# A change to a kernel

A Trainium2 kernel in raw Bass. Each change is traced through the code before it is run; then its result is given, and at the end why.

## The inputs

From the reference program:

~~~python
D_MODEL = 1024
BATCH = 1
SEQ = 512
DEPTH = 2
CHUNK = 64
N_META = 16
N_MIXERS = 2
D_FF = 4 * D_MODEL
EPS = 1e-6
M_HEADS = 8
M_DQK = D_MODEL // (2 * M_HEADS)
M_DV = D_MODEL // M_HEADS
M_QK = M_HEADS * M_DQK
M_V = M_HEADS * M_DV
M_IN = 2 * M_QK + 2 * M_V + 2 * M_HEADS
M_CHUNK = 64
A_HEADS = 8
A_DH = D_MODEL // (2 * A_HEADS)
A_DV = 2 * A_DH
Q_BLOCK = 128
SUBLN_EPS = 1e-5
N_MLSTM = (DEPTH + 1) // 2
N_DIFF = DEPTH // 2
kernel_name = "hybrid_mlstm_diffattn_stream_encoder"
_drawn_inputs = setup_inputs
def setup_inputs(seed: int = 0) -> dict:
    key = jax.random.key(seed)
    ks = jax.random.split(key, 16)
    nrm = jax.random.normal
    f32 = jnp.float32
    x = nrm(ks[0], (BATCH, SEQ, D_MODEL), f32)
    meta_tokens = nrm(ks[1], (N_META, D_MODEL), f32)
    norm_gains = 1.0 + 0.02 * nrm(ks[2], (DEPTH, 2, D_MODEL), f32)
    mlstm_w_in = nrm(ks[3], (N_MLSTM, D_MODEL, M_IN), f32) * D_MODEL ** -0.5
    ig_bias = 0.1 * nrm(ks[4], (N_MLSTM, M_HEADS), f32)
    fg_bias = jnp.linspace(3.0, 6.0, M_HEADS, dtype=f32)[None, :] + 0.1 * nrm(ks[5], (N_MLSTM, M_HEADS), f32)
    mlstm_b_gate = jnp.concatenate([ig_bias, fg_bias], axis=-1)
    mlstm_head_gain = 1.0 + 0.02 * nrm(ks[6], (N_MLSTM, M_V), f32)
    mlstm_w_out = nrm(ks[7], (N_MLSTM, M_V, D_MODEL), f32) * M_V ** -0.5
    diff_w_in = nrm(ks[8], (N_DIFF, D_MODEL, 3 * D_MODEL), f32) * D_MODEL ** -0.5
    diff_lambda = 0.1 * nrm(ks[9], (N_DIFF, 4, A_DH), f32)
    diff_head_gain = 1.0 + 0.02 * nrm(ks[10], (N_DIFF, A_HEADS * A_DV), f32)
    diff_w_out = nrm(ks[11], (N_DIFF, A_HEADS * A_DV, D_MODEL), f32) * (A_HEADS * A_DV) ** -0.5
    mlp_w_up = nrm(ks[12], (DEPTH, D_MODEL, D_FF), f32) * D_MODEL ** -0.5
    mlp_w_down = nrm(ks[13], (DEPTH, D_FF, D_MODEL), f32) * D_FF ** -0.5
    final_gain = 1.0 + 0.02 * nrm(ks[14], (D_MODEL,), f32)
    return {"x": x, "meta_tokens": meta_tokens, "norm_gains": norm_gains,
            "mlstm_w_in": mlstm_w_in, "mlstm_b_gate": mlstm_b_gate,
            "mlstm_head_gain": mlstm_head_gain, "mlstm_w_out": mlstm_w_out,
            "diff_w_in": diff_w_in, "diff_lambda": diff_lambda,
            "diff_head_gain": diff_head_gain, "diff_w_out": diff_w_out,
            "mlp_w_up": mlp_w_up, "mlp_w_down": mlp_w_down, "final_gain": final_gain}
def setup_inputs(seed=0):
    import zlib
    import numpy as np
    out = dict(_drawn_inputs(seed))
    spreads = {}
    factors = {'mlstm_head_gain': 5.08, 'diff_lambda': 8.0, 'diff_head_gain': 7.245, 'final_gain': 2.853}
    for name, (base, spread) in spreads.items():
        noise = np.random.default_rng([zlib.crc32(name.encode()), seed]).standard_normal(out[name].shape)
        drawn = base * np.exp(spread * noise) if base else spread * noise
        out[name] = __import__('jax').numpy.asarray(drawn.astype(out[name].dtype))
    for name, factor in factors.items():
        out[name] = (out[name] * factor).astype(out[name].dtype)
    return out
~~~

## The kernel

This version passes the check below. Parts that the changes do not touch are left out, as marked.

~~~python
from contextlib import ExitStack
import math
import concourse.bass as bass
from concourse import mybir
ALU = mybir.AluOpType
ACT = mybir.ActivationFunctionType
AX = mybir.AxisListType
F32 = mybir.dt.float32
F32R = mybir.dt.float32r
BF16 = mybir.dt.bfloat16
ds = bass.ds
P = 128
D = 1024
NMETA = 16
X = 512
T = NMETA + X
HALF = T // 2
CB = D // P
# ... lines 19 to 63 left out
ALL = [(0, HALF), (HALF, HALF)]
SEQ = [(NMETA, X)]
# ... lines 66 to 84 left out
def wait(eng, sem, value):
    if not isinstance(value, int) or value > 0:
        eng.wait_ge(sem, value)
# ... lines 88 to 98 left out
def program(nc, a, out):
    with ExitStack() as ctx:
        cursor = [(nc.sbuf_base + 63) // 64 * 64]
        limit = nc.sbuf_usable_end
        def place(name, shape, dt, where, end):
            size = 2 if dt == BF16 else 4
            for n in shape[1:]:
                size *= n
            size = (size + 31) // 32 * 32
            assert where[0] + size <= end, (name, where[0] + size - end)
            t = nc.alloc_sbuf_tensor_at(name, shape, dt, offset=where[0])
            where[0] += size
            return t
# ... lines 112 to 115 left out
        yh = new("yh", [P, CB, T], F32R)
        yl = new("yl", [P, CB, T], F32R)
# ... lines 118 to 125 left out
        tbuf = new("tbuf", [P, T])
        abuf_at = cursor[0]
        abuf = new("abuf", [P, T])
# ... lines 129 to 134 left out
        gains = new("gains", [P, 56])
# ... lines 136 to 138 left out
        bias_f = new("bias_f", [64, 1])
        stat = new("stat", [P, 2, 8])
        lam = new("lam", [P, 8])
        ucol = new("ucol", [P, 5, HEADS])
        arena = cursor[0]
        w0 = [arena]
        xin = place("xin", [P, 4, D], F32, w0, limit)
# ... lines 146 to 151 stand in the diff
        dmat = place("dmat", [P, DW], F32, w0, limit)
        phi, plo = (place(n, [P, DW], F32R, w0, limit) for n in ("phi", "plo"))
        dsum_at = w0[0]
        dsum = place("dsum", [P, T], F32, w0, limit)
        dsl = place("dsl", [P, T], F32R, [dsum_at], limit)
        dsh = place("dsh", [P, T], F32R, w0, limit)
        ks, qhs, qls, vh, vl, of, mbc, nmbc = (
# ... lines 159 to 162 left out
        w0 = [arena]
# ... lines 164 to 175 left out
        tb = [tbuf, place("tbuf1", [P, T], F32, w0, limit)]
        ab = [abuf, place("abuf1", [P, T], F32, w0, limit)]
# ... lines 178 to 180 left out
        w0 = [a_at]
# ... lines 182 to 188 left out
        w0 = [arena]
# ... lines 190 to 213 left out
        es = [[place("e00", [P, T], F32, w0, limit), place("e01", [P, T], F32, w0, limit)],
              [tbuf, place("e11", [P, T], F32, w0, limit)]]
        zf = place("zf", [P, X], F32, w0, limit)
        sqh1 = place("sqh1", [P, X], F32R, w0, limit)
        sql1 = place("sql1", [P, X], F32R, [abuf_at + 4 * NMETA], limit)
        hg = place("hg", [P, CB, X], F32, [y_at], y_end)
        fin = place("fin", [P, 4, D], F32, [arena], limit)
        ps = ctx.enter_context(nc.psum_tensor("ps", [P, 8, 512], F32))
        gate_rows = nc.dram_tensor("gate_rows", [2 * HEADS, T], F32).ap()
        def sem(name):
            return ctx.enter_context(nc.semaphore(name))
        def sems(names):
            return [sem(n) for n in names.split()]
        raw_in = [sem(f"raw_in{i}") for i in range(RAW)]
        mrow_in = [sem(f"mrow_in{i}") for i in range(2)]
        nrow_in = [sem(f"nrow_in{i}") for i in range(2)]
# ... lines 230 to 236 stand in the diff
        sqa_done, ah_done, a_ready = sems("sqa_done ah_done a_ready")
        m_raw = [sem(f"m_raw{i}") for i in range(RAW)]
        m_hi, m_lo, s_made, m_done, c_done, m_relu, m_evac = sems("m_hi m_lo s_made m_done c_done m_relu m_evac")
        yn_done, t_made, th_done, tl_done, y2_hi, y2_lo, t1_done = sems("yn_done t_made th_done tl_done y2_hi y2_lo t1_done")
        gate_mm, gate_dve, gate_act, u_t, ucol_rd = sems("gate_mm gate_dve gate_act u_t ucol_rd")
        sq_hi, sq_lo, sq_hi1, sq_lo1 = sems("sq_hi sq_lo sq_hi1 sq_lo1")
        p_done, ph_done, vh_done, vl_done = sems("p_done ph_done vh_done vl_done")
        stack_hi, stack_lo, v_t, dexp, dready, emn_done = sems(
            "stack_hi stack_lo v_t dexp dready emn_done")
        s_done, p_ready, pv_done, den_done, num_rd, den_sq, x_rd, ssq_done, t_rd = sems(
            "s_done p_ready pv_done den_done num_rd den_sq x_rd ssq_done t_rd")
        dsum_first, dsum_done, dsh_done, dsl_done = sems("dsum_first dsum_done dsh_done dsl_done")
        lsig, w_done, hln_done, e_done, rs_rd, z_mul, zh_rd, z_ready = sems(
# ... lines 250 to 253 left out
        qhi_done, qlo_done, khi_done, klo_done, v_t1, vt_rd1, meta_t, meta_rd = sems(
            "qhi_done qlo_done khi_done klo_done v_t1 vt_rd1 meta_t meta_rd")
        pv_done1, pv_rd1, ssq_done1, hln_done1, rs_rd1, z_mul1, zh_rd1 = sems(
# ... lines 257 to 260 left out
        rden_rd, e1_rd, attn_rd, at_t, at_rd, atl_rd = sems("rden_rd e1_rd attn_rd at_t at_rd atl_rd")
        mask_base, mask_half, mask_made, qm_done, vtl_rd1, metal_rd, vm_rd1, vm_dup, meta_dup = sems(
            "mask_base mask_half mask_made qm_done vtl_rd1 metal_rd vm_rd1 vm_dup meta_dup")
        lam_dve, lam_act = sems("lam_dve lam_act")
        hg_done, fsum, fln, frs, fmul_act, fmul_dve = sems("hg_done fsum fln frs fmul_act fmul_dve")
# ... lines 266 to 275 left out
        def tokens(t, spans):
            return halves(t) if len(spans) == 2 else t[:, NMETA:T]
        def mlp_shape(layer):
            return (0, HALF) if layer == 0 else (NMETA, X // 2)
# ... lines 280 to 304 left out
        def _(sp):
# ... lines 306 to 314 left out
            def load(slot, src, split=None):
                if split is not None:
                    sp.wait_ge(split_lo, split)
                sp.dma_start(raw[:, slot, :, :], src).then_inc(raw_in[slot], 16)
            def load_unit(slot, src, split):
                sp.wait_ge(split_lo, split)
# ... lines 321 to 324 left out
            def head0(h, split):
                for j in range(3):
                    if split is not None:
                        sp.wait_ge(split_lo, split + j)
# ... lines 329 to 375 left out
        def _(pool):
# ... lines 377 to 389 left out
            for c in range(1, CB):
                pool.wait_ge(sq_done, c + 1)
                wait(pool, acc_done, c if c > 1 else 0)
                nc.gpsimd.tensor_tensor(acc[:, :], abuf[:, :] if c == 1 else acc[:, :], (abuf, tbuf)[c % 2][:, :],
                                        ALU.add).then_inc(acc_done, 2 if c == 1 else 1)
# ... lines 395 to 401 left out
            def m_row(n, p):
                pool.dma_start(mbc[p][:, :], gate_rows[ds(n, 1), :].broadcast_to([P, T])).then_inc(mrow_in[p], 16)
            def nm_row(n, p):
                pool.dma_start(nmbc[p][:, :], gate_rows[ds(n + HEADS, 1), :].broadcast_to([P, T])).then_inc(nrow_in[p], 16)
# ... lines 406 to 425 left out
            pool.dma_start(lamv[:, :, :], a["diff_lambda"][0:1].broadcast_to([P, 4, DQK])).then_inc(lamv_in, 16)
# ... lines 427 to 434 left out
            nc.gpsimd.affine_select(out=kmask[0:64, :], in_=kmask[0:64, :], compare_op=ALU.is_ge, fill=0.0,
                                    base=-NMETA - 64, pattern=[[1, T]], channel_multiplier=-P).then_inc(mask_base, 1)
# ... lines 437 to 439 left out
            nc.gpsimd.affine_select(out=kmask[0:64, :], in_=kmask[0:64, :], compare_op=ALU.is_ge, fill=0.0,
                                    base=NMETA + P - 1, pattern=[[-1, T]], channel_multiplier=P).then_inc(mask_base, 1)
# ... lines 442 to 451 left out
            with pool.Fori(0, HEADS) as i:
                pool.wait_ge(sq_hi1, i + 1)
                nc.gpsimd.tensor_tensor(sql1[:, :], abuf[:, NMETA:T], sqh1[:, :].bitcast(F32),
                                        ALU.subtract).then_inc(sq_lo1, 1)
        @block.scalar
        def _(act):
            def copy(o, i, scale=1.0):
                return nc.scalar.activation(o, i, ACT.Copy, scale=scale)
            def split(u, k, layer):
                if k % 2 == 0:
                    o = u - (U_OUT0, U_OUT1)[layer]
                    act.wait_ge(raw_in[k // 2], 32 * layer + 16 + 16 * (o == 6) if k == 2 else 16 * layer + 16)
                wait(act, unit_done, u - RING + 1)
                copy(wh[:, k, :, :], raw[:, k // 2, :, P * (k % 2):P * (k % 2) + P]).then_inc(split_hi, 1)
            def split_unit(u, j, layer, head):
                act.wait_ge(unit_in[j], head * 16 + (CAME[layer][j] + 1) * 16)
                if layer == 0 and j == 0:
                    act.wait_ge(half_in, head * 16 + 16)
                wait(act, unit_done, u - 2)
                copy(wh[:, j, :, :], raw[:, j // 2, :, P * (j % 2):P * (j % 2) + P]).then_inc(split_hi, 1)
# ... lines 472 to 480 stand in the diff
                nc.scalar.activation(tokens(rb[:, :], spans), src, ACT.Ln, bias=eps_d[:, 0:1], scale=1.0 / D).then_inc(ln_done, 1)
                act.wait_ge(ln_done, n + 1)
                nc.scalar.activation(tokens(rb[:, :], spans), tokens(rb[:, :], spans), ACT.Exp, scale=-0.5).then_inc(rb_ready, 1)
            nc.scalar.preload_act_table_set("natural_log_exp_and_others")
            act.dma_start(gain_rows[:, :], a["norm_gains"].rearrange("l n (c p) -> (l n c) p", p=P)).then_inc(gains_in, 16)
            act.dma_start(meta_in[:, :], a["meta_tokens"]).then_inc(meta_come, 16)
            for n, (name, first) in enumerate((("mlstm_head_gain", "l"), ("diff_head_gain", "l"), ("final_gain", ""))):
                src = a[name].rearrange("l (c p) -> (l c) p" if first else "(c p) -> c p", p=P)
                act.dma_start(more_rows[8 * n:8 * n + 8, :], src).then_inc(more_in, 16)
            act.wait_ge(meta_t0, 1)
            copy(h[:, :, 0:NMETA], ps[:, 7, 0:P].rearrange("p (c t) -> p c t", t=NMETA)).then_inc(hm_rd, 1)
            act.wait_ge(hm_rd, 1)
# ... lines 493 to 499 stand in the diff
            norm_factor(0, ALL, 4)
            fg = slice(FG_ROW, FG_ROW + HEADS)
            act.wait_ge(gate_dve, 2)
            nc.scalar.activation(gabs[fg, :], gx[fg, :], ACT.Abs).then_inc(gate_act, 1)
            act.wait_ge(gate_act, 1)
            nc.scalar.activation(gexp[fg, :], gabs[fg, :], ACT.Exp, scale=-1.0).then_inc(gate_act, 1)
# ... lines 506 to 518 left out
            def step0(hd, par, pair):
                n1, nxt = hd + 1, exists(hd + 1)
                first = isinstance(hd, int) and hd < 0
                if exists(hd):
                    wait(act, pv_done, hd)
                    for n, (c0, c1) in enumerate(P_CUTS):
                        act.wait_ge(p_done, hd * len(P_CUTS) + (n + 1))
                        rows = 16 if c0 == D_FULL else P
                        copy(phi[0:rows, c0:c1], dmat[0:rows, c0:c1]).then_inc(ph_done, 1)
                if nxt and not first:
                    split_unit(n1 * 3 + 2, 2, 0, n1)
                if exists(hd):
                    act.wait_ge(dsum_done, hd + 1)
                    copy(dsh[:, :], dsum[:, :]).then_inc(dsh_done, 1)
                if exists(hd):
                    act.wait_ge(evac, hd * 3 + 3)
                    wait(act, w_done, hd)
                    nc.scalar.activation(tbuf[:, :], of[par][:, :], ACT.Abs).then_inc(lsig, 1)
                    act.wait_ge(lsig, hd * 3 + 1)
                    nc.scalar.activation(tbuf[:, :], tbuf[:, :], ACT.Exp, scale=-1.0).then_inc(lsig, 1)
                    act.wait_ge(lsig, hd * 3 + 2)
                    nc.scalar.activation(tbuf[:, :], tbuf[:, :], ACT.Ln, bias=1.0).then_inc(lsig, 1)
                if nxt:
                    act.wait_ge(evac, n1 * 3 + 1)
                    wait(act, s_done, hd)
                    copy(ks[1 - par][0:64, :], qkf[64:128, :])
                    copy(qhs[1 - par][0:64, :], qkf[0:64, :])
                    copy(qhs[1 - par][64:128, :], qkf[0:64, :]).then_inc(stack_hi, 1)
                    if first:
                        act.wait_ge(u_t, 1)
                        copy(ucol[:, 0:4, :], ps[:, B_SUM, 0:32].rearrange("p (s g) -> p s g", s=4))
                        copy(ucol[0:16, 4, :], ps[0:16, B_SUM, 32:40])
                        copy(gains[:, 32:56], ps[:, B_SUM, 64:88]).then_inc(ucol_rd, 1)
                elif exists(hd):
                    act.wait_ge(unit_done, U_OUT0)
                    split(U_OUT0 + 2, 2, 0)
                    split(U_OUT0 + 3, 3, 0)
                if exists(hd):
# ... lines 557 to 559 left out
                    for b, t0, t1 in ((B_ND, 0, QSPLIT), (B_ND + 1, QSPLIT, T)):
                        copy(nf[:, t0:t1], ps[:, b, 0:t1 - t0], gains[:, ds(hd + 32, 1)])
                        last = nc.scalar.activation(abuf[:, t0:t1], ps[:, b, 0:t1 - t0], ACT.Square)
                    last.then_inc(num_rd, 1)
                    act.wait_ge(num_rd, hd + 1)
                    copy(sqh[:, :], abuf[:, :]).then_inc(sq_hi, 1)
                if nxt and not first:
                    decays(n1, par, pair)
                if exists(hd):
                    act.wait_ge(den_done, hd + 1)
                    nc.scalar.activation(acc[:, 0:QSPLIT], ps[:, B_ND, 0:QSPLIT], ACT.Square)
                    nc.scalar.activation(acc[:, QSPLIT:T], ps[:, B_ND + 1, 0:T - QSPLIT], ACT.Square).then_inc(den_sq, 1)
# ... lines 572 to 581 left out
                if nxt:
                    act.wait_ge(v_t, n1 + 1)
                    wait(act, pv_done, hd)
                    copy(vh[1 - par][:, 0:4, :], ps[:, B_ND, :].rearrange("p (s e) -> p s e", e=P))
                    copy(vh[1 - par][0:16, 4, :], ps[0:16, B_ND + 1, 0:P]).then_inc(vh_done, 1)
# ... lines 587 to 591 left out
                if exists(hd):
                    act.wait_ge(z_mul, hd + 1)
                    copy(ah[:, ds(hd, 1), :].rearrange("p o t -> p (o t)"), nf[:, :]).then_inc(zh_rd, 1)
            heads_loop(act, 1, step0, tail=0)
            def plain_hi(layer, i, m):
# ... lines 597 to 601 left out
                copy(hi[1 - i % 2][:, slots(i, m), :], raw[:, i % 2, :, P * m:P * m + P]).then_inc(m_hi, 1)
            def out_product(layer, base, n, spans):
                for k in range(8):
                    if k < 4:
                        split(base + k + 4, k, layer)
# ... lines 607 to 609 left out
                    norm_prep(n, k, spans)
            def base_h(n):
                return 8 * (n - 1)
            def mlp(layer, spans):
# ... lines 614 to 616 left out
                def form_hi(i, group):
# ... lines 618 to 620 left out
                    copy(hi[1 - i % 2][:, rows, :], lof[1 - i % 2][:, rows, :]).then_inc(m_hi, 1)
                def natural_hi(i, both):
                    act.wait_ge(m_raw[i % 2], 16 * (PAIRS // 2 * layer + i // 2 + 1))
                    act.wait_ge(m_done, items + last_use(i, "A12" if both else "A22"))
                    if both:
                        copy(hi[1 - i % 2][:, 0:8, :], raw[:, i % 2, :, 0:P]).then_inc(m_hi, 1)
                    else:
                        copy(hi[1 - i % 2][:, 24:28, :], raw[:, i % 2, 4:8, P:2 * P]).then_inc(m_hi, 1)
                def snap(i):
                    act.wait_ge(m_done, items + DONE[i, "A11"])
                    wait(act, c_done, 7 * (ranks + RANK[i] - 1) - 7 + SUMS["U2"])
                    copy(t1[:, 0:w], ps[:, bank_of(i, "A11"), 0:w]).then_inc(t1_done, 1)
# ... lines 633 to 636 left out
                def squares(i, m):
# ... lines 638 to 644 left out
                    nc.scalar.activation(ab[m][:, t0:T], tb[m][:, t0:T], ACT.Square).then_inc(sqa_done, 1)
                    nc.scalar.activation(ah[:, k, t0:T], tb[m][:, t0:T], ACT.Square).then_inc(ah_done, 1)
                def last_down(i, m):
# ... lines 648 to 651 left out
                    else:
                        wait(act, acc_done, 32 + k)
                        nc.scalar.activation(abuf[:, NMETA:T], h[:, k, NMETA:T], ACT.Square).then_inc(sq_done, 1)
                        copy(hg[:, k, :], h[:, k, NMETA:T], gains[:, 48 + k:49 + k]).then_inc(hg_done, 1)
# ... lines 656 to 660 left out
                def scaled_hi(q):
                    act.wait_ge(yn_done, 8 * layer + 8)
                    act.wait_ge(m_done, items + DONE[3, 1])
                    copy(yh[:, 2 * q:2 * q + 2, t0:T], yn[q][:, :, t0:T]).then_inc(y2_hi, 1)
                def forms_hi(n):
                    act.wait_ge(t_made, 8 * layer + 2 * n + 2)
                    f = (0, 2, 1, 3)[n]
                    copy(th[:, f, :, 0:w], tf[:, f, :, 0:w]).then_inc(th_done, 1)
# ... lines 669 to 709 left out
            out_product(0, U_OUT0, 1, ALL)
            act.wait_ge(lam_dve, 2)
            nc.scalar.activation(lam[:, 2:4], lam[:, 0:2], ACT.Exp).then_inc(lam_act, 1)
            mlp(0, ALL)
            act.wait_ge(m_done, N_DONE)
            split_unit(U_IN1 + 2, 2, 1, 0)
            norm_factor(2, ALL)
            def scores(n, i, c):
# ... lines 718 to 720 left out
                w = NMETA + P * (i + 1)
# ... lines 722 to 727 left out
            def turned(hd, n, i):
# ... lines 729 to 731 left out
                copy(ath[:, 0:i + 1, P * i:P * (i + 1)],
                     ps[:, B_TR1, 0:P * (i + 1)].rearrange("p (s t) -> p s t", t=P)).then_inc(at_rd, 1)
            def keys_hi(par, c):
                b0, b1 = 64 * c, 64 - 64 * c
                k = kf1[b0:b0 + 64, :]
                copy(khm[1 - par][c][b0:b0 + 64, :], k)
                copy(klh[1 - par][c][b1:b1 + 64, :], k).then_inc(khi_done, 1)
            def step1(hd, par, pair):
# ... lines 740 to 745 left out
                if exists(hd):
                    act.wait_ge(v_t1, hd + 1)
                    copy(vth1[par][:, :, :], ps[:, B_TR1, :].rearrange("p (s e) -> p s e", e=P)).then_inc(vt_rd1, 1)
                    copy(vmeta[par][0:16, :], ps[0:16, B_TR1 + 1, 0:P]).then_inc(vm_rd1, 1)
                    act.wait_ge(vm_rd1, hd + 1)
                    copy(vmeta[par][32:48, :], vmeta[par][0:16, :].bitcast(F32)).then_inc(vm_dup, 1)
                    if exists(n1):
                        split_unit(n1 * 3 + (U_IN1 + 2), 2, 1, n1)
                    else:
                        act.wait_ge(unit_done, U_OUT1)
                        split(U_OUT1 + 2, 2, 1)
                if exists(hd - 1):
                    act.wait_ge(meta_t, hd)
                    copy(att_meta[0:16, :], ps[0:NMETA, B_TR1, :]).then_inc(meta_rd, 1)
                    act.wait_ge(meta_rd, hd)
                    copy(att_meta[64:80, :], att_meta[0:16, :].bitcast(F32)).then_inc(meta_dup, 1)
# ... lines 762 to 764 left out
                if exists(hd - 1):
                    act.wait_ge(pv_done1, hd)
                    wait(act, z_ready, hd + (HEADS - 1))
                    copy(zf[:, :], ps[:, B_PV1, :], gains[:, ds(hd + 39, 1)])
                    nc.scalar.activation(abuf[:, NMETA:T], ps[:, B_PV1, :], ACT.Square).then_inc(pv_rd1, 1)
                    act.wait_ge(pv_rd1, hd)
                    copy(sqh1[:, :], abuf[:, NMETA:T]).then_inc(sq_hi1, 1)
                if exists(hd):
                    turned(hd, hd * 4, 0)
                if exists(n1):
                    act.wait_ge(evac, n1 * 3 + (U_IN1 + 1))
                    wait(act, sc_done[1], hd * 4)
                    for c in range(2):
                        b0 = 64 * c
                        last = copy(qst[1 - par][c][b0:b0 + 64, :], qf1[b0:b0 + 64, NMETA:T], SCORE_SCALE)
# ... lines 780 to 784 left out
                if exists(n1):
                    for c in range(2):
                        b0 = 64 * c
                        last = copy(qm[1 - par][c][b0:b0 + 64, :], qf1[b0:b0 + 64, NMETA:T], SCORE_SCALE)
                    last.then_inc(qm_done, 1)
                    split_unit(n1 * 3 + (U_IN1 + 3), 0, 1, n1 + 1)
                elif exists(hd):
                    split(U_OUT1 + 3, 3, 1)
# ... lines 793 to 801 left out
                if exists(hd - 1):
                    act.wait_ge(ssq_done1, hd)
                    nc.scalar.activation(acc[:, NMETA:T], ps[:, B_PV1, :], ACT.Ln, bias=eps_s[:, 0:1]).then_inc(hln_done1, 1)
                    act.wait_ge(hln_done1, hd)
                    nc.scalar.activation(acc[:, NMETA:T], acc[:, NMETA:T], ACT.Exp, scale=-0.5).then_inc(rs_rd1, 1)
                if exists(n1):
                    split_unit(n1 * 3 + (U_IN1 + 4), 1, 1, n1 + 1)
                if exists(hd - 1):
                    act.wait_ge(z_mul1, hd)
                    copy(ah[:, ds(hd - 1, 1), NMETA:T].rearrange("p o t -> p (o t)"), zf[:, :]).then_inc(zh_rd1, 1)
# ... lines 812 to 819 left out
            for i in range(4):
                act.wait_ge(out_t[0], i + 1)
                copy(fin[:, i, 0:X], ps[:, OUT_BANKS[i][0], :], lam[:, i:i + 1]).then_inc(fmul_act, 1)
        @block.vector
        def _(dve):
            V = nc.vector
            def split(u, k):
                dve.wait_ge(split_hi, u + 1)
                V.tensor_tensor(wl[:, k, :, :], raw[:, k // 2, :, P * (k % 2):P * (k % 2) + P],
                                wh[:, k, :, :].bitcast(F32), ALU.subtract).then_inc(split_lo, 1)
            def norm_prep(n, b, spans):
                t0 = spans[0][0]
                dve.wait_ge(yh_done, 8 * n + b + 1)
                V.scalar_tensor_tensor(yl[:, b, t0:T], h[:, b, t0:T], gains[:, 8 * n + b:8 * n + b + 1],
                                       yh[:, b, t0:T].bitcast(F32), ALU.mult, ALU.subtract).then_inc(y_ready, 1)
                dve.wait_ge(sq_done, 8 * n + b + 1)
                if b == 0:
                    V.tensor_copy(acc[:, t0:T], abuf[:, t0:T]).then_inc(acc_done, 1)
                else:
                    dve.wait_ge(acc_done, 8 * n + b)
                    V.tensor_tensor(acc[:, t0:T], acc[:, t0:T], abuf[:, t0:T], ALU.add).then_inc(acc_done, 1)
            def scaled(u, k, spans, dest, src=None):
                dve.wait_ge(unit_done, u + 1)
                V.tensor_tensor(tokens(dest, spans), src or banks(k, spans), tokens(rb[:, :], spans), ALU.mult).then_inc(evac, 1)
            dve.wait_ge(gain_t, 1)
            V.tensor_copy(gains[:, 0:32], ps[:, 6, 0:32]).then_inc(gain_rd, 1)
            def x_out(c):
# ... lines 847 to 852 stand in the diff
            V.tensor_copy(gwh[:, :, 0:HEADS], graw[:, :, 0:HEADS])
            V.tensor_copy(gwh[:, :, FG_ROW:FG_ROW + HEADS], graw[:, :, HEADS:2 * HEADS]).then_inc(gwh_done, 1)
            dve.wait_ge(gwh_done, 1)
# ... lines 856 to 869 stand in the diff
            dve.wait_ge(gate_mm, 1)
            V.tensor_tensor(halves(gx[fg, :]), ps[fg, 6:8, 0:HALF], halves(rb[fg, :]), ALU.mult).then_inc(gate_dve, 1)
            dve.wait_ge(gate_dve, 1)
            V.tensor_scalar(gx[fg, :], gx[fg, :], bias_f[fg, 0:1], None, ALU.add).then_inc(gate_dve, 1)
            V.tensor_tensor(halves(gi[:, :]), ps[ig, 6:8, 0:HALF], halves(rb[ig, :]), ALU.mult).then_inc(gate_dve, 1)
            dve.wait_ge(gate_dve, 3)
            V.tensor_scalar(gi[:, :], gi[:, :], bias_i[:, 0:1], None, ALU.add).then_inc(gate_dve, 1)
            dve.wait_ge(gate_act, 3)
            V.scalar_tensor_tensor(glf[ig, :], gx[fg, :], 0.0, gln[fg, :], ALU.min, ALU.subtract).then_inc(gate_dve, 1)
            dve.wait_ge(gate_dve, 5)
            dve.wait_ge(consts, 6)
            V.tensor_tensor_scan(gb[:, :], gone[ig, :], glf[ig, :], 0.0, ALU.mult, ALU.add).then_inc(gate_dve, 1)
            dve.wait_ge(gate_dve, 6)
            V.tensor_tensor(gu[:, :], gi[:, :], gb[:, :], ALU.subtract).then_inc(gate_dve, 1)
# ... lines 884 to 888 left out
            V.tensor_scalar(gnm[:, :], gnm[:, :], -1.0, NM_MAX, ALU.mult, ALU.min).then_inc(gate_dve, 1)
# ... lines 890 to 904 left out
            def step0(hd, par, pair):
                n1, nxt = hd + 1, exists(hd + 1)
                first = isinstance(hd, int) and hd < 0
                if exists(hd):
# ... lines 909 to 911 left out
                    for n, (b, w, c0) in enumerate(P_BANKS):
                        ins = V.scalar_tensor_tensor(dm[:, c0:c0 + w], ps[:, b, 0:w], SCORE_SCALE, dm[:, c0:c0 + w],
                                                     ALU.mult, ALU.mult)
                        if n in (1, 3):
                            ins.then_inc(p_done, 1)
                    V.scalar_tensor_tensor(dm[0:16, D_FULL:DW], ps[0:16, B_S0 + 3, 272:288], SCORE_SCALE,
                                           dm[0:16, D_FULL:DW], ALU.mult, ALU.mult).then_inc(p_done, 1)
                    wait(dve, pv_done, hd)
                    for n, (c0, c1) in enumerate(P_CUTS):
                        rows = 16 if c0 == D_FULL else P
                        dve.wait_ge(ph_done, hd * len(P_CUTS) + (n + 1))
                        last = V.tensor_tensor(plo[0:rows, c0:c1], dm[0:rows, c0:c1],
                                               phi[0:rows, c0:c1].bitcast(F32), ALU.subtract)
                    last.then_inc(p_ready, 1)
                    column_sums(hd)
                    if nxt:
                        scaled(n1 * 3, 0, ALL, qkf[:, :])
                        split(n1 * 3 + 2, 2)
                    dve.wait_ge(dsh_done, hd + 1)
                    V.tensor_tensor(dsl[:, :], dsum[:, :], dsh[:, :].bitcast(F32), ALU.subtract).then_inc(dsl_done, 1)
                    dve.wait_ge(lsig, hd * 3 + 3)
                    V.scalar_tensor_tensor(of[par][:, :], of[par][:, :], 0.0, tbuf[:, :], ALU.min, ALU.subtract).then_inc(w_done, 1)
                if nxt:
                    if first:
                        scaled(0, 0, ALL, qkf[:, :])
                        scaled(1, 1, ALL, vf0[:, :])
                        scaled(2, 0, ALL, of[0][:, :], ps[:, 4:6, 0:HALF])
                    dve.wait_ge(stack_hi, n1 + 1)
                    q, k = qkf[0:64, :], qkf[64:128, :]
                    V.tensor_tensor(ks[1 - par][64:128, :], k, ks[1 - par][0:64, :].bitcast(F32), ALU.subtract)
                    V.tensor_tensor(qls[1 - par][0:64, :], q, qhs[1 - par][0:64, :].bitcast(F32),
                                    ALU.subtract).then_inc(stack_lo, 1)
                if exists(hd):
                    dve.wait_ge(sq_hi, hd + 1)
                    V.tensor_tensor(sql[:, :], abuf[:, :], sqh[:, :].bitcast(F32), ALU.subtract).then_inc(sq_lo, 1)
                if nxt and not first:
                    wait(dve, v_t, n1)
                    scaled(n1 * 3 + 1, 1, ALL, vf0[:, :])
# ... lines 950 to 953 left out
                if nxt:
                    split(n1 * 3 + 3, 0)
                elif exists(hd):
                    split(U_OUT0 + 2, 2)
                    split(U_OUT0 + 3, 3)
                if exists(hd):
                    dve.wait_ge(ssq_done, hd + 1)
                    dve.wait_ge(x_rd, hd + 1)
                    V.scalar_tensor_tensor(acc[:, 0:QSPLIT], acc[:, 0:QSPLIT], EPS, ps[:, B_ND, 0:QSPLIT],
                                           ALU.mult, ALU.add)
                    V.scalar_tensor_tensor(acc[:, QSPLIT:T], acc[:, QSPLIT:T], EPS, ps[:, B_ND + 1, 0:T - QSPLIT],
                                           ALU.mult, ALU.add).then_inc(t_rd, 1)
                if nxt and not first:
                    split(n1 * 3 + 4, 1)
                if exists(hd):
                    dve.wait_ge(hln_done, hd + 1)
                    dve.wait_ge(w_done, hd + 1)
                    V.scalar_tensor_tensor(acc[:, :], acc[:, :], -0.5, of[par][:, :], ALU.mult, ALU.add).then_inc(e_done, 1)
                if nxt and not first:
                    scaled(n1 * 3 + 2, 0, ALL, of[1 - par][:, :])
                if first:
                    dve.wait_ge(ucol_rd, 1)
                    split(4, 1)
                if exists(hd):
                    dve.wait_ge(rs_rd, hd + 1)
                    V.tensor_tensor(nf[:, :], nf[:, :], acc[:, :], ALU.mult).then_inc(z_mul, 1)
                if nxt:
                    dve.wait_ge(vh_done, n1 + 1)
                    V.tensor_tensor(vl[1 - par][:, 0:4, :], ps[:, B_ND, :].rearrange("p (s e) -> p s e", e=P),
                                    vh[1 - par][:, 0:4, :].bitcast(F32), ALU.subtract)
                    V.tensor_tensor(vl[1 - par][0:16, 4, :], ps[0:16, B_ND + 1, 0:P],
                                    vh[1 - par][0:16, 4, :].bitcast(F32), ALU.subtract).then_inc(vl_done, 1)
                if exists(hd):
                    dve.wait_ge(zh_rd, hd + 1)
                    V.tensor_tensor(blk(al, hd), nf[:, :], blk(ah, hd).bitcast(F32), ALU.subtract).then_inc(z_ready, 1)
# ... lines 989 to 996 left out
            def plain_lo(layer, i, m):
                dve.wait_ge(m_hi, layer * N_READY + READY[i, m])
                V.tensor_tensor(lo[1 - i % 2][:, slots(i, m), :], raw[:, i % 2, :, P * m:P * m + P],
                                hi[1 - i % 2][:, slots(i, m), :].bitcast(F32), ALU.subtract).then_inc(m_lo, 1)
            def out_product(layer, base, n, spans):
                for k in range(8):
                    residual(base + k, k, k, spans, ready=n, src=ps[:, 2 * (k % 4):2 * (k % 4) + 2, 0:HALF] if n == 1 else None)
                    if k < 4:
                        split(base + k + 4, k)
                    elif k < 6:
                        plain_lo(layer, 0, k - 4)
                    norm_prep(n, k, spans)
            def mlp(layer, spans):
# ... lines 1010 to 1012 left out
                gain = lambda kb: gains[:, 8 * norm + kb:8 * norm + kb + 1]
                def form(i, name, after):
# ... lines 1015 to 1018 left out
                    x, y, op = {"S1": (a21, a22, ALU.add), "S3": (a11, a21, ALU.subtract),
                                "S2": (f[:, 16:20, :], a11, ALU.subtract), "S4": (a12, f[:, 8:12, :], ALU.subtract)}[name]
# ... lines 1021 to 1027 left out
                def form_lo(i, group):
# ... lines 1029 to 1031 left out
                    V.tensor_tensor(lo[1 - i % 2][:, rows, :], lof[1 - i % 2][:, rows, :],
                                    hi[1 - i % 2][:, rows, :].bitcast(F32), ALU.subtract).then_inc(m_lo, 1)
                def natural_lo(i, both):
                    dve.wait_ge(m_hi, layer * N_READY + READY[i, "A1" if both else "A22"])
                    rows, src = (slice(0, 8), raw[:, i % 2, :, 0:P]) if both else (slice(24, 28), raw[:, i % 2, 4:8, P:2 * P])
                    V.tensor_tensor(lo[1 - i % 2][:, rows, :], src, hi[1 - i % 2][:, rows, :].bitcast(F32),
                                    ALU.subtract).then_inc(m_lo, 1)
# ... lines 1039 to 1073 left out
                def act_lo(i, m):
                    b, k = block_of(i, m), 2 * (i % 8) + m
                    dve.wait_ge(ah_done, b + 1)
                    V.tensor_tensor(al[:, k, t0:T], ab[m][:, t0:T], ah[:, k, t0:T].bitcast(F32), ALU.subtract).then_inc(a_ready, 1)
                def evacuate(i, m):
                    dve.wait_ge(m_done, items + DONE[i, m])
                    src = plain_out(layer, i, m)
                    if is_up(i):
# ... lines 1082 to 1084 left out
                        V.scalar_tensor_tensor(tokens(tb[m][:, :], spans), src, 0.0, tokens(rb[:, :], spans),
                                               ALU.max, ALU.mult).then_inc(m_evac, 1)
# ... lines 1087 to 1089 left out
                    if i >= PAIRS - 4:
# ... lines 1091 to 1094 left out
                        else:
                            dve.wait_ge(sq_done, 32 + k + 1)
                            if k == 0:
                                V.tensor_copy(acc[:, NMETA:T], abuf[:, NMETA:T]).then_inc(acc_done, 1)
                            else:
                                dve.wait_ge(acc_done, 32 + k)
                                V.tensor_tensor(acc[:, NMETA:T], acc[:, NMETA:T], abuf[:, NMETA:T], ALU.add).then_inc(acc_done, 1)
                def scaled_y(b0):
# ... lines 1103 to 1105 left out
                    for b in range(b0, b0 + 4):
                        V.scalar_tensor_tensor(yn[b // 2][:, b % 2, t0:T], h[:, b, t0:T], gain(b), rb[:, t0:T],
                                               ALU.mult, ALU.mult).then_inc(yn_done, 1)
                def y_forms(n):
# ... lines 1110 to 1114 left out
                    for q in range(2):
                        top, low, o = yn[q], yn[2 + q], slice(2 * q, 2 * q + 2)
                        x, y = ((top[:, :, mid:T], top[:, :, t0:mid]), (low[:, :, mid:T], top[:, :, mid:T]),
                                (low[:, :, mid:T], tf[:, 0, o, 0:w]), (low[:, :, t0:mid], tf[:, 1, o, 0:w]))[n]
                        V.tensor_tensor(tf[:, f, o, 0:w], x, y, ALU.subtract).then_inc(t_made, 1)
                def scaled_lo(q):
                    dve.wait_ge(y2_hi, 4 * layer + q + 1)
                    V.tensor_tensor(yl[:, 2 * q:2 * q + 2, t0:T], yn[q][:, :, t0:T],
                                    yh[:, 2 * q:2 * q + 2, t0:T].bitcast(F32), ALU.subtract).then_inc(y2_lo, 1)
                def forms_lo(n):
# ... lines 1125 to 1127 left out
                    V.tensor_tensor(tl[:, f, :, 0:w], tf[:, f, :, 0:w], th[:, f, :, 0:w].bitcast(F32), ALU.subtract).then_inc(tl_done, 1)
# ... lines 1129 to 1193 left out
            V.tensor_tensor(lamv[:, 2, :], lamv[:, 2, :], lamv[:, 3, :], ALU.mult).then_inc(lam_dve, 1)
# ... lines 1195 to 1197 left out
            V.scalar_tensor_tensor(lam[:, 4:5], lam[:, 3:4], -LAMBDA_INIT, lam[:, 2:3], ALU.add, ALU.subtract).then_inc(lam_dve, 1)
            V.tensor_scalar(gains[:, 40:48], gains[:, 40:48], 1.0 - LAMBDA_INIT, None, ALU.mult).then_inc(lam_dve, 1)
# ... lines 1200 to 1216 left out
            def weights(hd, n, i):
# ... lines 1218 to 1223 left out
                V.tensor_scalar(e[1][:, 0:w], e[1][:, 0:w], stat[:, i % 2, 5:6], lam[:, 4:5], ALU.mult, ALU.mult).then_inc(e1_rd, 1)
# ... lines 1225 to 1228 left out
                V.scalar_tensor_tensor(attn[:, i, 0:w], e[0][:, 0:w], stat[:, i % 2, 4:5], e[1][:, 0:w],
                                       ALU.mult, ALU.add).then_inc(attn_rd, 1)
            def keys_lo(n1, par, c):
                dve.wait_ge(khi_done, n1 * 2 + (c + 1))
                b0 = 64 * c
                V.tensor_tensor(klh[1 - par][c][b0:b0 + 64, :], kf1[b0:b0 + 64, :],
                                khm[1 - par][c][b0:b0 + 64, :].bitcast(F32), ALU.subtract).then_inc(klo_done, 1)
            def turned_lo(n, i):
                dve.wait_ge(at_rd, n + 1)
                V.tensor_tensor(atl[:, 0:i + 1, P * i:P * (i + 1)],
                                ps[:, B_TR1, 0:P * (i + 1)].rearrange("p (s t) -> p s t", t=P),
                                ath[:, 0:i + 1, P * i:P * (i + 1)].bitcast(F32), ALU.subtract).then_inc(atl_rd, 1)
            def values_lo(hd, par):
# ... lines 1242 to 1245 left out
                V.tensor_tensor(vmeta[par][64:80, :], ps[0:16, B_TR1 + 1, 0:P],
                                vmeta[par][0:16, :].bitcast(F32), ALU.subtract).then_inc(vtl_rd1, 1)
            def meta_lo(hd):
                dve.wait_ge(meta_rd, hd + 1)
                V.tensor_tensor(att_meta[32:48, :], ps[0:NMETA, B_TR1, :],
                                att_meta[0:16, :].bitcast(F32), ALU.subtract).then_inc(metal_rd, 1)
            def step1(hd, par, pair):
# ... lines 1253 to 1285 left out
                if exists(n1):
                    keys_lo(n1, par, 0)
                    split(n1 * 3 + (U_IN1 + 3), 0)
                elif exists(hd):
                    split(U_OUT1 + 3, 3)
# ... lines 1291 to 1296 left out
                if exists(hd - 1):
                    dve.wait_ge(rs_rd1, hd)
                    V.tensor_tensor(zf[:, :], zf[:, :], acc[:, NMETA:T], ALU.mult).then_inc(z_mul1, 1)
                if exists(n1):
                    wait(dve, v_t1, n1)
                    scaled(n1 * 3 + (U_IN1 + 2), 0, ALL, vf1[:, :],
# ... lines 1303 to 1306 left out
                if exists(n1):
                    split(n1 * 3 + (U_IN1 + 4), 1)
                if exists(hd - 1):
                    dve.wait_ge(zh_rd1, hd)
                    V.tensor_tensor(blk(al, hd - 1)[:, NMETA:T], zf[:, :], blk(ah, hd - 1)[:, NMETA:T].bitcast(F32),
                                    ALU.subtract).then_inc(z_ready, 1)
# ... lines 1313 to 1316 left out
            for i in range(4):
                dve.wait_ge(out_t[1], i + 1)
                V.tensor_scalar(fin[:, i, X:D], ps[:, OUT_BANKS[i][1], :], lam[:, i:i + 1], None, ALU.mult).then_inc(fmul_dve, 1)
        @block.tensor
        def _(pe):
            mm = nc.tensor.matmul
            def blocks(u, slot, mh, ml, spans, bank, free, kb0=0, kb1=CB, block_wait=None):
# ... lines 1324 to 1326 left out
                for kb in range(kb0, kb1):
                    if block_wait is not None:
                        block_wait(kb)
                    for n, (w, m) in enumerate(((wh, mh), (wh, ml), (wl, mh))):
                        for s, (t0, w_) in enumerate(spans):
                            last = mm(ps[:, bank + s, 0:w_], w[:, slot, kb, :], m[:, kb, t0:t0 + w_],
                                      start=(kb == 0 and n == 0), stop=(kb == CB - 1 and n == 2))
# ... lines 1334 to 1340 left out
            def mean_squares(n, spans, bank=B_SUM):
                pe.wait_ge(acc_done, 8 * n + 8)
# ... lines 1343 to 1345 left out
            def y_block(n):
                return lambda kb: pe.wait_ge(y_ready, 8 * n + kb + 1)
            def z_block(layer):
                return lambda kb: pe.wait_ge(z_ready, HEADS * layer + kb + 1)
            def part0(n1, j, kb0, kb1):
# ... lines 1351 to 1354 left out
                blocks(n1 * 3 + j, j, yh, yl, ALL, bank, 0 if first else n1 * 3 + min(j, 1), kb0, kb1)
            def out_part0(k, kb0, kb1):
                if kb0 == 0 and k > 0:
                    pe.wait_ge(p_ready, HEADS)
                blocks(U_OUT0 + k, k, ah, al, ALL, 2 * k, U_OUT0, kb0, kb1, z_block(0))
# ... lines 1360 to 1370 left out
            def step0(hd, par, pair):
# ... lines 1372 to 1409 left out
                if exists(hd):
                    pe.wait_ge(den_sq, hd + 1)
                    pe.wait_ge(sq_lo, hd + 1)
                    for b, t0, t1 in ((B_ND, 0, QSPLIT), (B_ND + 1, QSPLIT, T)):
                        for m, sq in enumerate((sqh, sql)):
                            last = mm(ps[:, b, 0:t1 - t0], head_mean[:, :], sq[:, t0:t1], start=(m == 0), stop=(m == 1))
# ... lines 1416 to 1426 left out
                    pe.wait_ge(ucol_rd, 1)
                if nxt:
                    pe.wait_ge(evac, n1 * 3 + 2)
                    wait(pe, t_rd, n1)
                    for s, (t0, w) in enumerate(TILES0):
                        o = ps[:, B_ND, P * s:P * (s + 1)] if w == P else ps[0:w, B_ND + 1, 0:P]
                        last = nc.tensor.transpose(o, vf0[:, t0:t0 + w], ident[:, :])
# ... lines 1434 to 1440 stand in the diff
            pe.wait_ge(ident_made, 1)
            pe.wait_ge(gains_in, 16)
            nc.tensor.transpose(ps[:, 6, 0:32], gain_rows[:, :], ident[0:32, 0:32]).then_inc(gain_t, 1)
            pe.wait_ge(meta_come, 16)
            for c in range(CB):
                last = nc.tensor.transpose(ps[:, 7, NMETA * c:NMETA * (c + 1)], meta_in[:, P * c:P * (c + 1)],
                                           ident[0:NMETA, 0:NMETA])
            last.then_inc(meta_t0, 1)
            turn_x(0)
            turn_x(1)
            pe.wait_ge(gw_ready, 1)
# ... lines 1452 to 1460 stand in the diff
                                  start=(kb == 0 and n == 0), stop=(kb == CB - 1 and n == 2))
                if kb == CB - 1:
                    last.then_inc(gate_mm, 1)
                    mean_squares(0, ALL, 4)
                if kb >= 1:
                    part0(0, 0, kb - 1, kb)
                if kb >= 4:
                    part0(0, 1, kb - 4, kb - 3)
# ... lines 1469 to 1476 left out
            for k in range(3, 8):
                blocks(U_OUT0 + k, k % 4, ah, al, ALL, 2 * (k % 4), U_OUT0 + k - 3)
# ... lines 1479 to 1485 left out
            def mlp(layer, spans):
# ... lines 1487 to 1491 left out
                def plain(i, m):
# ... lines 1493 to 1505 left out
                    mh, ml = (yh, yl) if is_up(i) else (ah, al)
                    for kb in range(CB):
                        if (i, m) == (0, 0):
                            pe.wait_ge(y_ready, 8 * norm + kb + 1)
                        if not is_up(i) and i % 8 == 4 and m == 0:
                            pe.wait_ge(a_ready, 8 * (4 * layer + i // 8) + kb + 1)
                        for n, (x, y) in enumerate(((hi, mh), (hi, ml), (lo, mh))):
                            for s, (c0, cw) in enumerate(spans):
                                last = mm(ps[:, b + s, 0:cw], x[half][:, 20 * m + kb, :], y[:, kb, c0:c0 + cw],
                                          start=(kb == 0 and n == 0), stop=(kb == CB - 1 and n == 2))
                    last.then_inc(m_done, 1)
                def product(i, name):
# ... lines 1518 to 1538 left out
                    for kb in range(4):
                        if name in FORM:
                            mh, ml = th[:, FORM[name], kb, 0:w], tl[:, FORM[name], kb, 0:w]
                        else:
                            k, n0 = (kb if name == "A11" else 4 + kb), (mid if name == "S4" else t0)
                            mh, ml = yh[:, k, n0:n0 + w], yl[:, k, n0:n0 + w]
                        for n, (x, y) in enumerate(((hi, mh), (hi, ml), (lo, mh))):
                            last = mm(ps[:, bank, 0:w], x[1 - i % 2][:, row + kb, :], y,
                                      start=(kb == 0 and n == 0), stop=(kb == 3 and n == 2))
# ... lines 1548 to 1558 left out
            mlp(0, ALL)
            def part(n1, j, kb0, kb1, block_wait=None):
# ... lines 1561 to 1567 left out
                blocks(n1 * 3 + (U_IN1 + j), j, yh, yl, SEQ if j == 0 else ALL, bank, free, kb0, kb1, block_wait)
            def scores(n, i, par):
                w = NMETA + P * (i + 1)
                cuts = [(0, w)] if i < 3 else ALL
# ... lines 1572 to 1579 left out
            def turn(n, i):
                pe.wait_ge(attn_rd, n + 1)
                wait(pe, atl_rd, n)
                for s in range(i + 1):
                    last = nc.tensor.transpose(ps[:, B_TR1, P * s:P * (s + 1)],
                                               attn[:, i, NMETA + P * s:NMETA + P * (s + 1)], ident[:, :])
# ... lines 1586 to 1596 left out
            def turn_meta(n):
                pe.wait_ge(vtl_rd1, min(n + 2, HEADS) if isinstance(n, int) else n + 2)
                pe.wait_ge(atl_rd, n * 4 + 4)
                for i in range(4):
                    last = nc.tensor.transpose(ps[0:NMETA, B_TR1, P * i:P * (i + 1)], attn[:, i, 0:NMETA], ident[:, :])
                last.then_inc(meta_t, 1)
            def squares(n):
                pe.wait_ge(pv_rd1, n + 1)
                pe.wait_ge(sq_lo1, n + 1)
                for m, sq in enumerate((sqh1, sql1)):
                    last = mm(ps[:, B_PV1, :], head_mean[:, :], sq[:, :], start=(m == 0), stop=(m == 1))
# ... lines 1608 to 1707 left out
            pe.wait_ge(acc_done, 40)
# ... lines 1709 to 1734 left out
~~~

## The check

Each version is built for the chip and then run in the instruction-level simulator with its race detector on. The run must end, and the outputs must be finite and agree with the reference within bounds. A version can fail by a data race, a semaphore race, a deadlock, NaN or inf, wrong values, a read of memory that it has not written, or a refusal by the build. The simulator fills memory that was never written with NaN and refuses most reads of bytes that still belong to an earlier tile.

## Change 1, to the kernel above

~~~diff
--- before.py
+++ after.py
@@ -146,6 +146,7 @@
         meta_in = place("meta_in", [NMETA, D], F32, w0, limit)
         gain_rows = place("gain_rows", [32, P], F32, w0, limit)
         more_rows = place("more_rows", [24, P], F32, w0, limit)
+        ym = place("ym", [P, CB, NMETA], F32, w0, limit)
         w0 = [arena]
         qkf, vf0, nf = (place(n, [P, T], F32, w0, limit) for n in ("qkf", "vf0", "nf"))
         sqh, sql = (place(n, [P, T], F32R, w0, limit) for n in ("sqh", "sql"))
@@ -230,7 +231,7 @@
         small_in, gains_in, more_in, meta_come, lamv_in, m_sent, nm_sent, out_sent = sems("small_in gains_in more_in meta_come lamv_in m_sent nm_sent out_sent")
         ones_made, consts, ident_made, gain_t, gain_rd, gw_zero, gwh_done, gw_ready = sems(
             "ones_made consts ident_made gain_t gain_rd gw_zero gwh_done gw_ready")
-        x_t, hx_rd, meta_t0, hm_rd = sems("x_t hx_rd meta_t0 hm_rd")
+        x_t, hx_rd, meta_t0, hm_rd, ym_made, ym_hi, ym_lo = sems("x_t hx_rd meta_t0 hm_rd ym_made ym_hi ym_lo")
         split_hi, split_lo, unit_done, evac = sems("split_hi split_lo unit_done evac")
         h_ready, yh_done, y_ready, sq_done, acc_done, sum_done, ln_done, rb_ready = sems(
             "h_ready yh_done y_ready sq_done acc_done sum_done ln_done rb_ready")
@@ -472,9 +473,8 @@
             def norm_prep(n, b, spans):
                 t0 = spans[0][0]
                 copy(yh[:, b, t0:T], h[:, b, t0:T], gains[:, 8 * n + b:8 * n + b + 1]).then_inc(yh_done, 1)
-                wait(act, acc_done, 8 * n + b if n > 0 else b - 1)
-                sq = tbuf if n == 0 and b % 2 else abuf
-                nc.scalar.activation(sq[:, t0:T], h[:, b, t0:T], ACT.Square).then_inc(sq_done, 1)
+                act.wait_ge(acc_done, 8 * n + b)
+                nc.scalar.activation(abuf[:, t0:T], h[:, b, t0:T], ACT.Square).then_inc(sq_done, 1)
             def norm_factor(n, spans, bank=B_SUM):
                 act.wait_ge(sum_done, n + 1)
                 src = ps[:, bank:bank + 2, 0:HALF] if len(spans) == 2 else ps[:, bank, 0:X]
@@ -493,7 +493,12 @@
             act.wait_ge(gain_rd, 1)
             for c in range(CB):
                 act.wait_ge(hx_rd, c + 1)
-                norm_prep(0, c, ALL)
+                copy(yh[:, c, NMETA:T], h[:, c, NMETA:T], gains[:, c:c + 1]).then_inc(yh_done, 1)
+                if c == 0:
+                    act.wait_ge(ym_made, 1)
+                    copy(yh[:, :, 0:NMETA], ym[:, :, :]).then_inc(ym_hi, 1)
+                wait(act, acc_done, c - 1)
+                nc.scalar.activation((tbuf if c % 2 else abuf)[:, :], h[:, c, :], ACT.Square).then_inc(sq_done, 1)
                 if c in (0, 2):
                     split_unit(c // 2, c // 2, 0, 0)
             split_unit(2, 2, 0, 0)
@@ -847,6 +852,11 @@
                 dve.wait_ge(x_t, c + 1)
                 V.tensor_copy(h[:, c, NMETA:T], ps[:, 4 + c % 2, :]).then_inc(hx_rd, 1)
             x_out(0)
+            dve.wait_ge(hm_rd, 1)
+            dve.wait_ge(gain_rd, 1)
+            V.tensor_tensor(ym[:, :, :], h[:, :, 0:NMETA],
+                            gains[:, 0:CB].rearrange("p (c o) -> p c o", o=1).broadcast_to([P, CB, NMETA]),
+                            ALU.mult).then_inc(ym_made, 1)
             x_out(1)
             dve.wait_ge(small_in, 3 * 16)
             dve.wait_ge(gw_zero, 2)
@@ -856,14 +866,20 @@
             V.tensor_tensor(gwl[:, :, 0:HEADS], graw[:, :, 0:HEADS], gwh[:, :, 0:HEADS].bitcast(F32), ALU.subtract)
             V.tensor_tensor(gwl[:, :, FG_ROW:FG_ROW + HEADS], graw[:, :, HEADS:2 * HEADS],
                             gwh[:, :, FG_ROW:FG_ROW + HEADS].bitcast(F32), ALU.subtract).then_inc(gw_ready, 1)
-            for c in range(CB):
+            dve.wait_ge(ym_hi, 1)
+            V.tensor_tensor(yl[:, :, 0:NMETA], ym[:, :, :], yh[:, :, 0:NMETA].bitcast(F32), ALU.subtract).then_inc(ym_lo, 1)
+            def low(c):
                 dve.wait_ge(yh_done, c + 1)
-                V.scalar_tensor_tensor(yl[:, c, :], h[:, c, :], gains[:, c:c + 1], yh[:, c, :].bitcast(F32),
+                V.scalar_tensor_tensor(yl[:, c, NMETA:T], ps[:, 4 + c % 2, :], gains[:, c:c + 1], yh[:, c, NMETA:T].bitcast(F32),
                                        ALU.mult, ALU.subtract).then_inc(y_ready, 1)
-                if c in (1, 3):
-                    split(c // 2, c // 2)
+            for c in range(0, CB, 2):
+                low(c)
+                low(c + 1)
+                if c in (0, 4):
+                    split(c // 4, c // 4)
                 if c + 2 < CB:
                     x_out(c + 2)
+                    x_out(c + 3)
             ig, fg = slice(0, HEADS), slice(FG_ROW, FG_ROW + HEADS)
             split(2, 2)
             dve.wait_ge(rb_ready, 1)
@@ -1434,7 +1450,7 @@
                     last.then_inc(v_t, 1)
             def turn_x(c):
                 pe.wait_ge(x_in[c // 2], 16)
-                wait(pe, hx_rd, c - 1)
+                wait(pe, y_ready, c - 1)
                 for i in range(4):
                     last = nc.tensor.transpose(ps[:, 4 + c % 2, P * i:P * (i + 1)], xin[:, i, P * c:P * (c + 1)], ident[:, :])
                 last.then_inc(x_t, 1)
@@ -1452,9 +1468,11 @@
             pe.wait_ge(gain_rd, 1)
             pe.wait_ge(hm_rd, 1)
             for kb in range(CB):
+                pe.wait_ge(y_ready, kb + 1)
                 if kb + 2 < CB:
                     turn_x(kb + 2)
-                pe.wait_ge(y_ready, kb + 1)
+                if kb == 0:
+                    pe.wait_ge(ym_lo, 1)
                 for n, (w, m) in enumerate(((gwh, yh), (gwh, yl), (gwl, yh))):
                     for s, (t0, w_) in enumerate(ALL):
                         last = mm(ps[0:40, 6 + s, 0:w_], w[:, kb, :], m[:, kb, t0:t0 + w_],
~~~

### Trace

1. The diff, hunk by hunk.
   - A new SBUF tensor `ym` [128, 8, 16] F32 (512 bytes per partition) goes after `more_rows`.
   - Semaphores `ym_made`, `ym_hi` and `ym_lo` are added.
   - ScalarE `norm_prep` loses its n == 0 case.
   - The ScalarE first loop writes `yh` columns NMETA:T per block. At c = 0 it writes all meta columns from `ym`. The Square keeps `tbuf`/`abuf` alternation.
   - VectorE forms `ym` between `x_out(0)` and `x_out(1)`.
   - VectorE forms the meta part of `yl` once. `low(c)` reads PSUM bank 4 + c%2 instead of `h`, and work runs in pairs.
   - `turn_x` waits for `y_ready` instead of `hx_rd`.
   - The PE loop waits for `y_ready` before `turn_x(kb + 2)`, and for `ym_lo` at kb = 0.

2. Does `ym` share bytes with something live? From the arena, `xin` takes 16384 bytes, `meta_in` 4096, `gain_rows` 512 and `more_rows` 512, so `ym` is at 21504..22016. In the second layout five tensors of 2112 bytes reach 10560. The tiles of 528, 400, 272, 144 and 16 columns give DW = 1360, so `dmat` ends at 16000, `phi` at 21440 and `plo` at 26880. `ym` lies in `plo`. The first write of `plo` is in `step0` for head 0, after `ph_done`, score matmuls and the gates. The last readers of `ym` are the ScalarE copy (`ym_hi`) and the VectorE subtract (`ym_lo`). VectorE itself waits for `ym_hi`, and PE waits for `ym_lo` before the matmuls whose `gate_mm` VectorE waits on. Both reads are therefore ordered before `plo`. The placement of the gate scratch tensors is left out.

3. Who writes the inputs of `ym`? `h[:, :, 0:NMETA]` is written by the ScalarE copy with `.then_inc(hm_rd, 1)`, and VectorE waits for `hm_rd` 1. `gains[:, 0:CB]` carries `gain_rd`, also waited for. The operand [128, 8, 1] is broadcast along its last dimension, a step of 0 on a free dimension, with partitions still on dimension 0. Both inputs start at partition 0, so the same quadrant holds. The shape [128, 8, 16] matches on all three operands.

4. Can the new wait for `hm_rd` block? PE issues the meta transposes and `meta_t0` before `turn_x(0)`. ScalarE needs only `meta_t0` to raise `hm_rd`. VectorE then writes `ym`, raises `ym_made` and continues to `x_out(1)`. ScalarE at c = 0 needs `hx_rd` 1, given by `x_out(0)`, then `ym_made` 1. No cycle there.

5. First trips of the main exchange. PE has issued `turn_x(0)` and `turn_x(1)`, whose waits have values -1 and 0 and are skipped. It waits for `gw_ready`, which VectorE raises before it waits for `ym_hi`. VectorE passes `ym_hi`, raises `ym_lo`, then `low(0)` needs `yh_done` 1 and `low(1)` needs `yh_done` 2; the latter needs `hx_rd` 2, already given by `x_out(1)`. At kb = 0 PE passes `y_ready` 1, issues `turn_x(2)` (`y_ready` 1 again), passes `ym_lo` and does the gates. At kb = 1 it needs `y_ready` 2 and issues `turn_x(3)` before its other work. VectorE, after `split(0, 0)`, waits in `x_out(2)` for `x_t` 3 and in `x_out(3)` for `x_t` 4. Both arrive without anything later from VectorE.

6. Does the later second split starve PE in the middle? `c in (0, 4)` with `c // 4` gives `split(0, 0)` and `split(1, 1)`. The first `part0(0, 1, ...)` is at kb = 4. `split(1, 1)` follows `low(4)` and `low(5)`. `low(5)` needs `x_out(5)`, thus `turn_x(5)`, issued at kb = 3 under `y_ready` 4. Nothing in that chain needs kb = 4. `split_hi` 2 comes from ScalarE at c = 2. So `split_lo` 2 is raised while PE is at kb = 4 or before it. The internal waits of `part0` are left out.

7. Last trips. `x_out(6)` needs `turn_x(6)`, at the head of kb = 4. `x_out(7)` needs `turn_x(7)`, at kb = 5 under `y_ready` 6, which `low(5)` gave. Then `low(6)` and `low(7)` give `y_ready` 8, and kb = 6 and 7 proceed. Eight increments each of `hx_rd`, `yh_done` and `y_ready` remain, so later totals of the form `8 * n + b + 1` keep their meaning.

8. Is a PSUM bank overwritten while VectorE still reads it? `turn_x(c)` writes bank 4 + c%2, last used by block c - 2. `y_ready` c - 1 means `low(c - 2)` has completed. Its `yh_done` wait follows `hx_rd` c - 1 on ScalarE, so `x_out(c - 2)` has also completed. For c = 3, bank 5: `low(1)` gives `y_ready` 2. For c = 7: `low(5)` gives 6. `mean_squares(0, ALL, 4)` writes banks 4 and 5 at kb = 7, after `y_ready` 8. The Trainium skill's page on PSUM asks for guarding by bank; this wait now covers both readers.

9. Is `low(c)` legal and equal in value? It has one PSUM input, a [P, 1] scalar and an SBUF input, so it keeps the PSUM page's limit of one PSUM tensor input. Bank 4 + c%2 still holds block c, because the next turn needs this very instruction. The bits equal those copied to `h`. `low(1)` runs after `x_t` 2, and the pairing never reads a bank before its `x_t`.

10. Are all columns of `yh` and `yl` written before PE reads them? For NMETA:T the chain is `yh_done` then `y_ready`. For 0:NMETA it is `ym_hi` then `ym_lo`, waited for at kb = 0, before the first matmul. Meta values are `ym` = h·gain in F32, high part the rounded copy, low part the difference; their sum is the product to F32 rounding.

11. Squares. At c = 2 the write of `abuf` waits for `acc_done` 1, which only Pool's first add, an increment of 2 after reading both buffers, can meet. At c = 3 the wait is 2, at c = 4 it is 3, after Pool's c = 2 add has read `abuf`. Skipping the wait at c = 0 and 1 touches fresh buffers. `h[:, c, :]` is complete by `hm_rd` and `hx_rd`. Later `norm_prep` calls have n > 0, and the old expression was then `8 * n + b` as well.

12. Weighing: no cycle, unordered access, unwritten byte or illegal operand appears. The riskiest new access is the second VectorE read of banks 4 and 5 in `low`, closed by `wait(pe, y_ready, c - 1)`. Residual risk lies in unprinted placements and the semaphore total. The forecast is that the version passes.

Verdict before the run: it passes the check (chance of passing: 88 in 100).

### Result

The version passed the check. It also gave the right result on a Trainium2 chip.

## Why change 1 passed

A near version failed with a data race:

~~~text
RaceCondition: Single-core race (core 0)
READ(gains_64) without proper synchronization with prior op WRITE(gains_64) which is DVE instruction #1, but this READ is only synchronized with DVE instructions through #0.
Prior Instruction I-2595 : DVE TensorCopy wait:S[gain_t]>=1 out=[dt.float32@gains_64_set:[[56, 128], [1, 32]]] in=[dt.float32@ps_set+3072:[[4096, 128], [1, 32]]]  update:S[gain_rd]++1
Current Instruction I-2599 : DVE TensorTensor wait:S[hm_rd]>=1 out=[dt.float32@ym_76_set:[[128, 128], [1, 128]]] in=[dt.float32@h_49_set:[[4224, 128], [528, 8], [1, 16]], dt.float32@gains_64_set:[[56, 128], [1, 8], [0, 16]]] op=AluOpType.mult  update:S[ym_made]++1
~~~

From that version to this one:

~~~diff
--- before.py
+++ after.py
@@ -854,4 +854,5 @@
             x_out(0)
             dve.wait_ge(hm_rd, 1)
+            dve.wait_ge(gain_rd, 1)
             V.tensor_tensor(ym[:, :, :], h[:, :, 0:NMETA],
                             gains[:, 0:CB].rearrange("p (c o) -> p c o", o=1).broadcast_to([P, CB, NMETA]),
~~~

The near version's fault sits where `ym` is formed. `V.tensor_copy(gains[:, 0:32], ...)` writes the gains on VectorE, and the new `V.tensor_tensor(ym[:, :, :], ...)` reads `gains[:, 0:CB]` on the same engine. The wait `dve.wait_ge(hm_rd, 1)` does not cover that write: ScalarE raises `hm_rd` after `meta_t0`, before its own `gain_rd` wait, and the printed PE lines before `turn_x(0)` do not wait for `gain_rd` either. The message names this pair, I-2595 and I-2599, with DVE ordered only through #0. The line `dve.wait_ge(gain_rd, 1)` closes it.

The rule comes from the message and the code: a VectorE read of what VectorE wrote earlier needs a wait that covers the write, or an explicit drain. The Trainium skill's VectorE page agrees that the DRAIN gives no such safety, but measured that one intervening DVE op removes the stale read. Here the copy in `x_out(0)` intervenes, so harm on a chip from the near version is unclear (not run).

The other delicate place is the second read of banks 4 and 5 in `low`. `wait(pe, y_ready, c - 1)` holds the next transposes until `low(c - 2)` has completed, and its `yh_done` wait implies that `x_out(c - 2)` has too. The meta columns are ordered by `ym_hi`, then `ym_lo`.

The trace in hindsight. The forecast was right. Step 3 settled the place that the near version broke: it paired `gains[:, 0:CB]` with `gain_rd` and found the wait, although step 12 ranked the bank reads as the riskiest access. Steps 5 to 8 decided the rest, with the exchange between `turn_x`, `x_out` and `low`. Recounted: `ym` at 21504..22016 lies inside `plo` at 21440..26880, and `turn_x(7)` waits for `y_ready` 6. Step 2 left the gate scratch placement open and step 6 the internal waits of `part0`, both on left-out lines; the pass settles both for the simulator, and the chip run gave the right result.

To carry over. When a change adds a VectorE instruction that reads a buffer written earlier on VectorE, check that a wait on VectorE, or an explicit drain, covers that write. When a second reader of a PSUM bank is added, check that the bank's next writer waits for the last reader.
